# A change to a kernel

A Trainium2 kernel in raw Bass. Each change is traced through the code before it is run; then its result is given, and at the end why.

## The inputs

From the reference program:

~~~python
D_MODEL = 1024
BATCH = 1
SEQ = 256
DEPTH = 2
N_A_LAYERS = DEPTH // 2
N_B_LAYERS = DEPTH - N_A_LAYERS
CONV_WIDTH = 3
D_FF = 2816
N_HEADS = 8
QK_NOPE_DIM = 128
QK_ROPE_DIM = 64
V_HEAD_DIM = 128
Q_LORA_RANK = 512
KV_LORA_RANK = 256
ROPE_THETA = 10000.0
RMS_EPS = 1e-6
Q_BLOCK = 128
DEPTH_2 = 1
GRID_W = 64
CTX_LEN = 256
N_MIXERS = 3
EPS = 1e-6
D_FF_2 = 4 * D_MODEL
N_DIRS = 2
GLA_HEADS = 4
GLA_DK = D_MODEL // 2
GLA_DV = D_MODEL
GLA_HK = GLA_DK // GLA_HEADS
GLA_HV = GLA_DV // GLA_HEADS
GLA_IN = 2 * GLA_DK + 2 * GLA_DV
GLA_GATE_RANK = 16
GLA_TAU = 16.0
GLA_CHUNK = 64
MLSTM_HEADS = 4
MLSTM_INNER = 2 * D_MODEL
MLSTM_HD = MLSTM_INNER // MLSTM_HEADS
MLSTM_QKV_BLOCK = 4
MLSTM_N_BLOCKS = MLSTM_INNER // MLSTM_QKV_BLOCK
MLSTM_CONV = 4
MLSTM_CHUNK = 64
POOL_WINDOWS = (2, 4, 8, 16)
POOL_GROUP = D_MODEL // len(POOL_WINDOWS)
_drawn_inputs = setup_inputs
def setup_inputs(seed=0):
    out = dict(first_inputs(seed))
    for name, value in second_inputs(seed + 1).items():
        if name != "x":
            out[name + "_2"] = value
    return out
def setup_inputs(seed=0):
    import zlib
    import numpy as np
    out = dict(_drawn_inputs(seed))
    spreads = {}
    factors = {'b_mix_norm': 8.0,
     'b_q_norm': 8.0,
     'kv_in_norm': 8.0,
     'kv_norm': 8.0,
     'ffn_norm': 3.268,
     'final_norm': 2.715,
     'ada_b_2': 3.254,
     'norm1_g_2': 6.989,
     'norm2_g_2': 19.681,
     'gla_b_a_2': 6.241,
     'gla_g_head_2': 8.0,
     'final_g_2': 7.732}
    for name, (base, spread) in spreads.items():
        noise = np.random.default_rng([zlib.crc32(name.encode()), seed]).standard_normal(out[name].shape)
        drawn = base * np.exp(spread * noise) if base else spread * noise
        out[name] = jnp.asarray(drawn.astype(out[name].dtype))
    for name, factor in factors.items():
        out[name] = (out[name] * factor).astype(out[name].dtype)
    return out
~~~

## The kernel

This version passes the check below. Parts that the changes do not touch are left out, as marked.

~~~python
from contextlib import ExitStack, contextmanager
import numpy as np
import concourse.bass as bass
from concourse import mybir
F32 = mybir.dt.float32
F32R = mybir.dt.float32r
ALU = mybir.AluOpType
ACT = mybir.ActivationFunctionType
AX = mybir.AxisListType
P = 128
T = 256
D = 1024
DC = D // P
# ... lines 14 to 20 left out
CH = 64
MC = 4096 // P
EPS = 1e-6
# ... lines 24 to 26 left out
RING = 4
LEAD = 3
# ... lines 29 to 38 stand in the diff
          ("gla_r", 8), ("gla_out", DC), ("mlp_up", MC), ("mlp_down", MC)]
UNITS = sum(n for _, n in PHASES)
ADA_TILES = 6 * DC
BEFORE_MLP = DC + 2 * FC + DC
PHASE_AT = {name: sum(n for _, n in PHASES[:i]) for i, (name, _) in enumerate(PHASES)}
# ... lines 44 to 51 stand in the diff
    late = iter([*range(2 * DC, 3 * DC), *range(4 * DC, 5 * DC)])
# ... lines 53 to 62 left out
ORDER = stream_order()
POSITIONS = len(ORDER)
POS = [p for p, (kind, _) in enumerate(ORDER) if kind == "w"]
SIDE_TILES = [*range(DC, 2 * DC), *range(3 * DC, 4 * DC)]
# ... lines 67 to 70 left out
VEC = {}
# ... lines 72 to 76 left out
NVEC = sum(n for _, n in VEC.values())
# ... lines 78 to 81 left out
NCST = sum(n for _, n in CST.values())
# ... lines 83 to 99 left out
    def take(self, sem, by=1):
        self.n[sem.name] = self.n.get(sem.name, 0) + by
        self.eng.wait_ge(sem, self.value(sem))
    def sig(self, ins, sem, by=1):
        self.n[sem.name] = self.n.get(sem.name, 0) + by
        ins.then_inc(sem, by)
# ... lines 106 to 119 left out
def at(t, k):
    return t[:, k * T:(k + 1) * T] if isinstance(k, int) else t[:, bass.ds(k * T, T)]
def ctx_chunks(beside, m):
    return [k for k in range(DC) if max(k - 1, 0) == m] if beside else []
def program(nc, stream, xT, ctxT, vec, cst, rot, wa2, crow, out):
    ctx = ExitStack()
    def sb(name, cols, dt=F32, stack=ctx, rows=P):
        return stack.enter_context(nc.sbuf_tensor(name, [rows, cols], dt))
    with ctx:
        raw = sb("raw", RING * D)
        whi = sb("whi", RING * D, F32R)
        wlo = sb("wlo", RING * D, F32R)
        h = sb("h", DC * T)
        vt = sb("vt", NVEC)
        ct = sb("ct", NCST)
# ... lines 135 to 137 left out
        rstd = sb("rstd", T)
        root = sb("root", T)
        ssum = sb("ssum", 2 * T)
        sq = sb("sq", 2 * T)
        mod = sb("mod", 64)
        gmod = sb("gmod", 3 * DC)
        moda = sb("moda", 64)
        spare = sb("spare", 8)
        cr = sb("cr", D)
        ee = sb("ee", 4 * GH)
        state = sb("state", 2 * GH * T)
        stage = ExitStack()
        x2 = sb("x2", 2 * DC * T, F32R, stage)
        xhi, xlo = x2[:, 0:DC * T], x2[:, DC * T:2 * DC * T]
        stage.close()
        stage = ExitStack()
# ... lines 154 to 156 left out
        stage = ExitStack()
# ... lines 158 to 164 left out
        stage = ExitStack()
        sb("mixer_held", DC * T, F32, stage)
        x_sq = sb("x_sq", DC * T, F32, stage)
        stage.close()
        EARLY = 2 * HEADS * T + HEADS * T + HP * T + HEADS * T + 2 * T + 2 * D + 4 * RQ * T + 4 * RK * T + 6 * T + 3 * 3 * P + 24
        stage = ExitStack()
        sb("down_held", 2 * FC * T + 4 * (T + 2) + 8 * T, F32, stage)
        side = sb("side", SIDE * D, F32, stage)
        stage.close()
        stage = ExitStack()
# ... lines 175 to 200 left out
        stage = ExitStack()
# ... lines 202 to 205 left out
        zhi = sb("zhi", DC * T, F32R, stage)
        zlo = sb("zlo", DC * T, F32R, stage)
        stage.close()
        stage = ExitStack()
# ... lines 210 to 231 left out
        stage = ExitStack()
        m2 = sb("m2", 2 * MC * T, F32R, stage)
# ... lines 234 to 244 stand in the diff
                named[name] = ctx.enter_context(nc.semaphore(name))
            return named[name]
        raw_ready = [ev(f"raw_ready{i}") for i in range(RING)]
        side_ready = [ev(f"side_ready{i}") for i in range(SIDE)]
        side_done = ev("side_done")
        hi_ready = ev("hi_ready")
        slots_done = ev("slots_done")
        pe_units = ev("pe_units")
        tile_read = ev("tile_read")
        xhi_ready = ev("xhi_ready")
        x_ready = ev("x_ready")
# ... lines 256 to 258 left out
        root_ready = ev("root_ready")
        rstd_ready = ev("rstd_ready")
# ... lines 261 to 264 left out
        y_f32 = ev("y_f32")
# ... lines 266 to 269 left out
        def col(name, k=0):
            return vt[:, VEC[name][0] + k:VEC[name][0] + k + 1]
        def vt_col(k):
            return vt[:, k:k + 1] if isinstance(k, int) else vt[:, bass.ds(k, 1)]
        def cst_of(name):
            return ct[:, CST[name][0]:CST[name][0] + CST[name][1]]
# ... lines 276 to 283 stand in the diff
            def load_group(first, done):
                for j in range(RING):
# ... lines 286 to 311 stand in the diff
                for p in range(first, last):
                    load_next(p)
                    kind, u = ORDER[p]
                    if kind == "w" and u in SIDE_BEHIND:
                        s = SIDE_BEHIND[u]
                        if s >= SIDE:
                            sp.wait_ge(side_done, s - SIDE + 1)
# ... lines 319 to 331 left out
            for n, (first, last) in enumerate(OUT_PARTS):
                sp.wait_ge(ev("out_chunk"), n + 1)
                sp.dma_start(out[:, first * T:last * T], h[:, first * T:last * T]).then_inc(ev("stored"), 16)
            sp.wait_ge(ev("stored"), 16 * len(OUT_PARTS))
        @block.gpsimd
        def _(pool):
            pool.wait_ge(pe_units, PHASE_AT["dkv"])
            pool.memset(kr[P // 2:P, 0:T], 0.0).then_inc(ev("key_zeros"), 1)
            pool.memset(kr[0:P // 2, T:2 * T], 0.0).then_inc(ev("key_zeros"), 1)
            pool.wait_ge(ev("first_stat"), 1)
# ... lines 342 to 345 left out
        def _(pe):
            c = Counts(pe)
            tile = [0]
            tiles_per = [0]
# ... lines 350 to 356 stand in the diff
                per = c.per.get("unit", 0)
                pos, step = c.position(u, per)
                if per and u >= PHASE_AT["mlp_down"]:
                    pos, step = POS[u + per] - per, per
                pe.wait_ge(slots_done, c.i * step + (pos + 1) if step else pos + 1)
                c.n["unit"] = u + 1
                return u % RING
            def halves_of(both, k):
                return both[:, :].rearrange("p (s n) -> p s n", s=2)[:, :, k * T:(k + 1) * T]
            def units(n, K, hi, lo, sizes=(BLK,), lag=RING, chunks=None, then=None, after=0, final=None, both=None):
# ... lines 367 to 385 left out
                for j in range(begin, n):
                    slot = slot_of_next_unit()
                    for b in range(sizes[j % len(sizes)]):
# ... lines 389 to 395 stand in the diff
                        if final is not None and k >= K - LATE and (k == K - 1 or blk < K):
# ... lines 397 to 448 left out
            def column_stat(last_square):
                c.n["root_ready"] = c.n.get("stat_ready", 0)
                c.again(root_ready)
                c.take(ssum_ready, 7)
                for tk in range(2):
                    pe.matmul(COLS[:, tk:tk + 1], ssum[:, tk * P:(tk + 1) * P], ones[:, 0:1], start=(tk == 0), stop=False)
                pe.wait_ge(ev(last_square), 1)
                for tk in range(2):
                    last = pe.matmul(COLS[:, tk:tk + 1], sq[:, T + tk * P:T + (tk + 1) * P], ones[:, 0:1], start=False,
                                     stop=(tk == 1))
                c.sig(last, stat_ready)
            def spread():
                pe.wait_ge(rstd_ready, c.n["stat_ready"])
                for tk in range(2):
                    last = pe.matmul(STAT[:, tk * P:(tk + 1) * P], factors[:, tk:tk + 1].to_broadcast([P, P]), ident,
                                     start=True, stop=True)
# ... lines 465 to 476 stand in the diff
# ... lines 477 to 621 left out
            def exponents(d, m):
# ... lines 623 to 633 left out
                if d:
                    pe.wait_ge(ev("factors"), 1)
                pe.matmul(STAT[:, T + 2 * n:T + 2 * n + 2], gates, cst_of("halves")[:, 2 * d:2 * d + 2], start=True, stop=True)\
                    .then_inc(ev("expo"), 1)
            def ctx_state(d):
# ... lines 639 to 641 left out
                pe.wait_ge(ev("factors"), 2)
                keys = ck if d else kt
                for m in range(GH):
                    dst = ps[STATE_BANKS[d][m // 2]][:, m % 2 * T:(m % 2 + 1) * T]
# ... lines 646 to 652 left out
            c.n["root_ready"] = c.n["stat_ready"]
            c.again(root_ready)
# ... lines 655 to 661 stand in the diff
            units(2, DC, xhi, xlo)
# ... lines 663 to 755 left out
# ... lines 756 to 771 stand in the diff
            units(4, MC, mhi, mlo, lag=2, both=m2)
            units(4, MC, mhi, mlo, lag=2)
# ... lines 774 to 776 left out
        def _(act):
            c = Counts(act)
            def settled():
                act.wait_ge(ev("tables"), 16)
            def hi(n=1):
                for _ in range(n):
                    u = c.n.get("hi_ready", 0)
                    if u >= UNITS:
                        return
                    s = u % RING
# ... lines 787 to 793 stand in the diff
                    if u >= RING:
                        act.wait_ge(pe_units, c.value(hi_ready, 1 - RING))
                    c.sig(act.activation(whi[:, s * D:(s + 1) * D], raw[:, r * D:(r + 1) * D], ACT.Copy), hi_ready)
# ... lines 797 to 814 left out
            def ffn_up(conv):
                base = VEC[conv][0]
                def steps(i, first):
                    for j in range(4):
# ... lines 819 to 833 left out
                        c.sig(act.activation(at(cv, j), U[:, j * (T + 2) + 2:(j + 1) * (T + 2)], ACT.Copy,
                                             scale=vt_col(i * 12 + (base + 3 * j + 2))), tap_ready)
# ... lines 836 to 840 left out
                c.sig(act.activation(at(sil, 1), at(cv, 2), ACT.Silu), sil_ready)
                act.activation(spare[:, 0:1], ones[:, 0:1], ACT.Sqrt)
# ... lines 843 to 848 stand in the diff
                    per[xhi_ready] = 4
                def four(i):
                    for m in range(4):
                        if not (ahead and i * 4 + m < ahead):
                            hi(units_per)
                        for k in ctx_chunks(beside_ctx, i * 4 + m):
                            c.take(ev("zc_raw"))
# ... lines 856 to 861 stand in the diff
                                                 scale=vt[:, bass.ds(i * 4 + (VEC[gain][0] + m), 1)]), xhi_ready)
# ... lines 863 to 870 stand in the diff
# ... lines 871 to 875 left out
# ... lines 876 to 915 stand in the diff
# ... lines 916 to 930 left out
            act.activation(ksq[:, :], kf[:, :], ACT.Square).then_inc(ev("kv_squares"), 1)
# ... lines 932 to 935 left out
            act.activation(khi[:, :], kf[:, :], ACT.Copy).then_inc(ev("khi_ready"), 1)
# ... lines 937 to 975 left out
            def ctx_square(b):
                half = slice(b * D, (b + 1) * D)
                act.activation(csq_c[:, half], c32[:, half], ACT.Square).then_inc(ev("ctx_squares"), 1)
# ... lines 979 to 985 stand in the diff
# ... lines 986 to 1017 left out
            c.n["tile_read"] += 8 + 4
# ... lines 1019 to 1023 left out
            def modulated(dst, s0, units_after=()):
                for k in range(DC):
                    c.take(a_ready)
                    c.sig(act.activation(at(dst, k), at(a32, k), ACT.Identity, bias=mod[:, s0 + k:s0 + k + 1]), xhi_ready)
                    if k in units_after:
                        hi()
# ... lines 1030 to 1181 left out
            head_root()
# ... lines 1183 to 1197 stand in the diff
                    act.wait_ge(y_ready, BEFORE_MLP + j - 3)
                act.wait_ge(ev("relus"), j + 1)
                c.sig(act.activation(at(ms, j % 4), at(mr, j % 4), ACT.Square), y_f32)
            inner_hi(MC - 1)
            def gained(k):
                act.activation(at(h, k), at(h, k), ACT.Copy, scale=col("g_fin2", k)).then_inc(ev("gained"), 1)
            def mlp_down(first, last=False):
                for m in range(2):
                    hi(4)
                    if last and m == 1:
# ... lines 1208 to 1212 left out
                        act.activation(at(sq, 1), at(h, DC - 1), ACT.Square).then_inc(ev("last_square"), 1)
                        act.wait_ge(ev("last_square"), 1)
# ... lines 1215 to 1223 left out
        def _(dve):
            c = Counts(dve)
            tile = [0]
            def lo(n=1):
                for _ in range(n):
                    u = c.n.get("unit", 0)
                    if u >= UNITS:
                        return
                    w = slice(u % RING * D, (u % RING + 1) * D)
                    pos = c.n.get("slots_done", 0)
                    assert ORDER[pos] == ("w", u)
                    r = slice(pos % RING * D, (pos % RING + 1) * D)
                    c.take(hi_ready)
                    c.sig(dve.tensor_tensor(wlo[:, w], raw[:, r], whi[:, w], ALU.subtract), slots_done)
                    c.n["unit"] = u + 1
            def link(ins):
                c.sig(ins, seq_dve)
                c.again(seq_dve)
            def result(n_units, width=T):
# ... lines 1243 to 1249 stand in the diff
                c.sig(dve.tensor_tensor(at(ssum, which), at(ssum, which), at(sq, k % 2), ALU.add), ssum_ready)
            def split_lo(k, gain):
                c.take(xhi_ready)
                c.sig(dve.scalar_tensor_tensor(out=at(xlo, k), in0=at(h, k), scalar=gain, in1=at(xhi, k),
                                               op0=ALU.mult, op1=ALU.subtract), x_ready)
# ... lines 1255 to 1258 left out
            def reciprocal_columns():
                c.take(root_ready)
                c.sig(dve.reciprocal(factors, root[:, 0:2]), rstd_ready)
                c.take(ev("spread"))
# ... lines 1263 to 1275 left out
            def mod_of(first, last, n, scale, gain):
                b = b_ada + first % 48
                link(dve.tensor_tensor(mod[:, first:last], moda[:, first:last], vt[:, b:b + last - first], ALU.add))
                if gain:
                    link(dve.scalar_tensor_tensor(out=gmod[:, n * DC:(n + 1) * DC], in0=mod[:, scale:scale + DC],
                                                  scalar=1.0, in1=vt[:, VEC[gain][0]:VEC[gain][0] + DC], op0=ALU.add,
                                                  op1=ALU.mult))
# ... lines 1283 to 1289 stand in the diff
                    landed = c.i * (16 * step // RING) + landed
                t = first if t is None else t
                dve.wait_ge(raw_ready[pos % RING], landed)
                tile_w = raw[:, pos % RING * D:(pos % RING + 1) * D]
                def into(k):
                    return moda[:, k:k + 1] if isinstance(k, int) else moda[:, bass.ds(k, 1)]
                if not of_tokens:
                    c.sig(dve.scalar_tensor_tensor(out=tile_w, in0=tile_w, scalar=1.0, in1=cr_ctx, op0=ALU.mult,
                                                   op1=ALU.mult, accum_out=into(t + 48)), slots_done)
                    return
                if of_context:
                    c.again(ada_spent)
                    c.sig(dve.scalar_tensor_tensor(out=ada_junk, in0=tile_w, scalar=1.0, in1=cr_ctx, op0=ALU.mult,
                                                   op1=ALU.mult, accum_out=into(t + 48)), ada_spent)
                c.sig(dve.scalar_tensor_tensor(out=tile_w, in0=tile_w, scalar=1.0, in1=cr[:, :], op0=ALU.mult,
                                               op1=ALU.mult, accum_out=into(t)), slots_done)
# ... lines 1306 to 1326 left out
            def ffn_up(conv):
# ... lines 1328 to 1351 left out
                per = {hi_ready: 4, "unit": 4, slots_done: 4, pe_units: 4, tile_read: 4, tap_ready: 4, conv_ready: 4,
                       sil_ready: 2, y_f32: 2, yhi_ready: 2, y_ready: 2, seq_dve: 4}
# ... lines 1354 to 1358 left out
                c.again(seq_dve)
# ... lines 1360 to 1365 stand in the diff
                    clear_sum()
                n = 4 * units_per
                squares = 8 if gained else 4
                per = {hi_ready: n, "unit": n, slots_done: n, pe_units: n, tile_read: 4, sq_ready: squares,
                       ssum_ready: squares}
# ... lines 1371 to 1376 left out
                def four(i):
                    def dots(m):
                        for k, behind in enumerate(ada_ms if ada_from is not None else ()):
                            if behind == m:
                                s = SIDE_TILES.index(ada_from) + k
                                if isinstance(i, int):
                                    side_dot(s + i * len(ada_ms), None, ada_from + k + i * len(ada_ms), ada_ctx)
# ... lines 1384 to 1390 stand in the diff
                            add_square(0)
# ... lines 1392 to 1394 left out
                    for m in range(4):
# ... lines 1396 to 1421 left out
                        if units_per > 1:
                            finish(m)
                            for k in ctx_chunks(beside_ctx, i * 4 + m):
                                c.take(ev("zc_hi"))
                                c.sig(dve.scalar_tensor_tensor(out=at(zlo, k), in0=at(c32, k),
                                                               scalar=mod[:, 6 * DC + k:6 * DC + k + 1],
# ... lines 1428 to 1437 stand in the diff
                    four(0)
# ... lines 1439 to 1442 left out
# ... lines 1443 to 1463 stand in the diff
                    c.take(yhi_ready)
# ... lines 1465 to 1472 stand in the diff
                    c.sig(dve.tensor_tensor(at(sil, 1), result(1), rstd[:, :], ALU.mult), tile_read)
# ... lines 1474 to 1480 stand in the diff
                    c.again(seq_dve)
# ... lines 1482 to 1492 stand in the diff
# ... lines 1493 to 1506 left out
# ... lines 1507 to 1513 stand in the diff
# ... lines 1514 to 1524 left out
            dve.tensor_tensor(klo[:, :], kf[:, :], khi[:, :], ALU.subtract).then_inc(ev("kv_latent"), 1)
# ... lines 1526 to 1550 left out
            c.n["tile_read"] += 4
# ... lines 1552 to 1635 left out
            def modulated(src, g0, s0, lo_dst, units_after=(), factor=rstd[:, :]):
                for k in range(DC + 2):
                    if k < DC:
                        c.sig(dve.scalar_tensor_tensor(out=at(a32, k), in0=at(src, k), scalar=gmod[:, g0 + k:g0 + k + 1],
                                                       in1=factor, op0=ALU.mult, op1=ALU.mult), a_ready)
                    if k >= 2:
                        c.take(xhi_ready)
                        c.sig(dve.scalar_tensor_tensor(out=at(lo_dst, k - 2), in0=at(a32, k - 2),
                                                       scalar=mod[:, s0 + k - 2:s0 + k - 1],
                                                       in1=at(xhi if lo_dst is xlo else zhi, k - 2), op0=ALU.add,
                                                       op1=ALU.subtract), x_ready)
                    if k in units_after:
                        lo()
# ... lines 1649 to 1702 left out
            ctx_keys_at = c.n["tile_read"] + 3
# ... lines 1704 to 1756 left out
            r_tiles = c.n["tile_read"] + 1 + 2 + 1 + GH + GH + 4 + 4
# ... lines 1758 to 1772 left out
            c.n["tile_read"] += tiles_here
# ... lines 1774 to 1777 left out
# ... lines 1778 to 1797 stand in the diff
            c.again(slots_done)
# ... lines 1799 to 1816 left out
            with c.loop(DC // 2 - 1, {hi_ready: 8, "unit": 8, slots_done: 8, pe_units: 8, tile_read: 2, sq_ready: 2,
                                      ssum_ready: 2, seq_dve: 2}) as i:
# ... lines 1819 to 1830 left out
def tiles(w, order=None, pad=0):
    K, M = w.shape[0] // P, w.shape[1] // P
# ... lines 1833 to 1838 left out
def wide(w):
    K, M = w.shape[0] // P, w.shape[1] // 512
# ... lines 1841 to 1868 left out
    weights = blocks.reshape(UNITS, BLK, P, P).transpose(0, 2, 1, 3).reshape(UNITS, P, D)
    ada = a["ada_w_2"][0].T.reshape(ADA_TILES, P, D)
    stream = np.stack([weights[n] if kind == "w" else ada[n] for kind, n in [*ORDER, *(("a", t) for t in SIDE_TILES)]])
# ... lines 1872 to 1874 left out
    vec = np.concatenate([
        columns(a["a_mix_norm"][0], 8), columns(a["ffn_norm"][0], 8), columns(a["kv_in_norm"], 8),
        columns(a["b_mix_norm"][0], 8), columns(a["b_q_norm"][0], 4), columns(a["kv_norm"], 2),
        columns(a["ffn_norm"][1], 8), columns(a["final_norm"], 8), columns(a["norm1_g_2"][0], 8),
        columns(a["norm2_g_2"][0], 8), columns(a["final_g_2"], 8), columns(a["gla_g_head_2"][0].reshape(-1), 8),
        columns(a["gla_b_a_2"][0].reshape(-1), 8), columns(a["ada_b_2"][0], 48), conv(a["a_conv"][0], np.arange(DC)), conv(a["ffn_conv"][0], gu),
# ... lines 1881 to 1885 left out
    eye, half = np.eye(P), P // 2
# ... lines 1887 to 1889 left out
    cst = np.concatenate([one, np.float32(EPS) * one, eye, upper, one, one, upper, lower, lower,
                          lower - eye, from_middle, upper, lower, to_middle, upper - eye,
                          (1 - late)[:, 0:1], one[:, 0:1], late[:, 0:1], one[:, 0:1], one[:, 0:1] - eye[:, 96:97]], 1).astype(np.float32)
# ... lines 1893 to 1903 left out
    crow = np.broadcast_to(np.concatenate([a["c_2"][0], a["c_ctx_2"]])[None, :], (P, 2 * D))
# ... lines 1905 to 1916 left out
~~~

## The check

Each version is built for the chip and then run in the instruction-level simulator with its race detector on. The run must end, and the outputs must be finite and agree with the reference within bounds. A version can fail by a data race, a semaphore race, a deadlock, NaN or inf, wrong values, a read of memory that it has not written, or a refusal by the build. The simulator fills memory that was never written with NaN and refuses most reads of bytes that still belong to an earlier tile. The race detector takes semaphore waits and drains, with what follows from them, as order. Queue order serves between TensorE's matmuls and transposes, except in the row-tile case below; on another engine it does not order a compute instruction's write after an earlier compute instruction's read, whatever the distance. It also counts as data races, when nothing orders them, two engines on one PSUM bank and 32-partition quadrant, reads included; two matmuls from different row tiles of one tiling mode into one bank and quadrant; and two Pool instructions in which different Q7 cores both read or both write the same 16 partitions, the cores being counted from each operand's start partition. A wait on an engine's compute instruction covers its earlier compute instructions. Most reads of SBUF or PSUM bytes last written under another tensor's name are refused, padding included.

## Change 1, to the kernel above

~~~diff
--- before.py
+++ after.py
@@ -29,10 +29,11 @@
 BLK = 8
 LATE = 4
 SIDE = 4
-OUT_PARTS = ((0, 4), (4, 6), (6, 8))
-WARM = 12
+OUT_PARTS = ((0, 2), (2, 4), (4, 6), (6, 8))
+WARM = 11
 TABLES_AT = 12
 GATE_ROWS = 3 * 32 + 2
+FREE_BANK_TILES = 4, 5, 6
 PHASES = [("mix_in", 3 * DC), ("mix_out", DC), ("up0", 2 * FC), ("down0", 3 * DC), ("dkv", 3), ("dq", 4),
           ("ukv", 4), ("uq", 6), ("attn_out", DC), ("up1", 2 * FC), ("down1", 3 * DC),
           ("ctx_gate", 1), ("ctx_k", 4), ("gate", 1), ("gla_q", 4), ("gla_k", 4), ("gla_v", 8), ("ctx_v", 8),
@@ -44,8 +45,9 @@
 assert PHASE_AT["up0"] % RING == 0 and LEAD == RING - 1
 def stream_order():
     after = {}
-    for j in range(DC):
-        after[LEAD + 3 * j + 2] = [j]
+    for j in range(DC - 2):
+        after[3 * j + 10] = [j]
+    after[3 * DC + LEAD - 1] = [DC - 2, DC - 1]
     for u, n in ((PHASE_AT["uq"] + 4, 1), (PHASE_AT["uq"] + 5, 1), (PHASE_AT["attn_out"], 1), (PHASE_AT["attn_out"] + 1, 5)):
         first = sum(len(t) for v, t in after.items() if PHASE_AT["uq"] <= v < u)
         after[u] = list(range(first, first + n))
@@ -234,11 +236,16 @@
         mhi, mlo = m2[:, 0:MC * T], m2[:, MC * T:2 * MC * T]
         mr = sb("mr", 4 * T, F32, stage)
         ms = sb("ms", 4 * T, F32, stage)
+        uhi = sb("uhi", DC * (T + 2), F32R, stage)
+        ulo = sb("ulo", DC * T, F32R, stage)
+        raw_bias = sb("raw_bias", 4, F32, stage)
         stage.close()
         ps = [ctx.enter_context(nc.psum_tensor(f"ps{i}", [P, 512], F32)) for i in range(8)]
         STAT = ps[4]
         VALUE_BANKS = 5, 6, 7, 2
         STATE_BANKS = ((5, 6), (7, 4))
+        def bank_of(t, lag=RING):
+            return ps[t + 1 if t in FREE_BANK_TILES else t % lag]
         named = {}
         def ev(name):
             if name not in named:
@@ -276,8 +283,14 @@
         def rot_of(name):
             return rt_tab[:, ROT[name][0]:ROT[name][0] + ROT[name][1]]
         ones, ident = cst_of("ones"), cst_of("ident")
+        by_chunk = uhi[:, :].rearrange("p (k n) -> p k n", n=T + 2)
+        SHIFT_HI, SHIFT_LO = by_chunk[:, :, T], by_chunk[:, :, T + 1]
         COLS, factors, RSTD = STAT[:, 3 * P:3 * P + 2], spare[:, 4:6], STAT[:, 0:T]
         ada_junk, cr_ctx = state[:, 0:D], state[:, D:2 * D]
+        def by_unit(t):
+            return t[:, :].rearrange("p (u c) -> p u c", u=RING)
+        def two_blocks(n):
+            return slice(2 * n * P, 2 * (n + 1) * P)
         block = ctx.enter_context(nc.Block())
         @block.sync
         def _(sp):
@@ -286,26 +299,28 @@
                     sp.wait_ge(slots_done, done + (j + 1))
                     sp.dma_start(raw[:, j * D:(j + 1) * D], stream[first + j]).then_inc(raw_ready[j], 16)
             def load(p):
-                sp.dma_start(raw[:, p * D:(p + 1) * D], stream[p]).then_inc(raw_ready[p], 16)
-            half = DC * T // 2
-            sp.dma_start(vt[:, :], vec).then_inc(ev("gains"), 16)
-            sp.dma_start(h[:, 0:half], xT[:, 0:half]).then_inc(ev("x_loaded0"), 16)
-            load(0)
-            sp.dma_start(h[:, half:], xT[:, half:]).then_inc(ev("x_loaded1"), 16)
-            load(1)
-            load(2)
-            sp.dma_start(ct[:, :], cst).then_inc(ev("tables"), 16)
-            load(3)
+                sp.dma_start(raw[:, p % RING * D:(p % RING + 1) * D], stream[p]).then_inc(raw_ready[p % RING], 16)
+            for n in range(DC // 2):
+                two = slice(2 * n * T, 2 * (n + 1) * T)
+                sp.dma_start(h[:, two], xT[:, two]).then_inc(ev(f"x_loaded{n}"), 16)
+                if n == 0:
+                    sp.dma_start(vt[:, 0:DC], vec[:, 0:DC]).then_inc(ev("gains"), 16)
+                sp.dma_start(by_unit(side)[:, :, two_blocks(n)], stream[0:RING, :, two_blocks(n)].rearrange("u p c -> p u c"))\
+                    .then_inc(ev(f"first_loaded{n}"), 16)
+            load(RING)
+            load(RING + 1)
+            sp.dma_start(ct[:, 0:P], cst[:, 0:P]).then_inc(ev("tables"), 16)
+            load(RING + 2)
+            load(RING + 3)
+            sp.dma_start(vt[:, DC:], vec[:, DC:]).then_inc(ev("gains"), 16)
             def load_next(p):
                 sp.wait_ge(slots_done, p - RING + 1)
                 sp.dma_start(raw[:, p % RING * D:(p % RING + 1) * D], stream[p]).then_inc(raw_ready[p % RING], 16)
-            load_next(RING)
+            sp.dma_start(cr_ctx, crow[:, D:2 * D]).then_inc(ev("c_loaded"), 16)
             sp.dma_start(cr[:, :], crow[:, 0:D]).then_inc(ev("c_loaded"), 16)
-            sp.dma_start(cr_ctx, crow[:, D:2 * D]).then_inc(ev("c_loaded"), 16)
-            for p in range(RING + 1, 2 * RING):
-                load_next(p)
             with sp.Fori(0, TABLES_AT) as g:
                 load_group(g * RING + 2 * RING, g * RING + RING)
+            sp.dma_start(ct[:, P:], cst[:, P:]).then_inc(ev("tables_late"), 16)
             sp.dma_start(wa2s[:, :], wa2).then_inc(ev("tables_late"), 16)
             sp.dma_start(rt_tab[:, :], rot).then_inc(ev("tables_late"), 16)
             def load_down(first, last):
@@ -350,7 +365,7 @@
             def tile_free(n, lag):
                 if c.i is not None:
                     pe.wait_ge(tile_read, c.i * tiles_per[0] + (n - lag + 1))
-                elif n - lag + 1 > 0:
+                elif n - lag + 1 > 0 and n not in FREE_BANK_TILES:
                     pe.wait_ge(tile_read, n - lag + 1)
             def slot_of_next_unit():
                 u = c.n.get("unit", 0)
@@ -389,7 +404,7 @@
                         t, k = tile[0] + blk // K, blk % K
                         if k == 0:
                             tile_free(t, lag)
-                        dst = ps[t % lag][:, 0:T]
+                        dst = bank_of(t, lag)[:, 0:T]
                         w = slice(slot * D + b * P, slot * D + (b + 1) * P)
                         if chunks is not None and j == 0 and begin == 0:
                             c.take(chunks)
@@ -465,12 +480,41 @@
                 c.sig(last, ev("spread"))
             def first_stat():
                 pe.wait_ge(ev("tables"), 16)
-                pe.wait_ge(ev("x_sums"), 2)
+                pe.wait_ge(ev("x_sums"), 1)
                 stat_of([x_sq[:, 0:T], x_sq[:, T:2 * T]])
+            def first_products(u, n, part):
+                for k in (2 * n, 2 * n + 1):
+                    w = slice(u * D + k * P, u * D + (k + 1) * P)
+                    weights, x = ((whi, xhi), (whi, xlo), (wlo, xhi))[part]
+                    last = pe.matmul(ps[u][:, 0:T], weights[:, w], at(x, k), start=(part == 0 and k == 0),
+                                     stop=(part == 2 and k == DC - 1))
+                return last
+            def first_four_units():
+                c.n["unit"] = RING
+                for n in range(DC // 2 - 1):
+                    pe.wait_ge(ev("first_hi"), n + 1)
+                    for u in range(RING):
+                        first_products(u, n, 0)
+                    c.take(x_ready, 2)
+                    for u in range(RING):
+                        first_products(u, n, 1)
+                    pe.wait_ge(ev("first_lo"), n + 1)
+                    for u in range(RING):
+                        first_products(u, n, 2)
+                pe.wait_ge(hi_ready, RING)
+                c.take(x_ready, 2)
+                pe.wait_ge(slots_done, RING)
+                for u in range(RING):
+                    for part in range(3):
+                        last = first_products(u, DC // 2 - 1, part)
+                    c.sig(last, pe_units)
+                tile[0] = RING
             pe.wait_ge(ev("pads"), 1)
             for _ in range(WARM):
                 pe.matmul(ps[7][:, 0:T], U[:, 0:P], U[:, 0:T], start=True, stop=True)
-            units(3 * DC, DC, xhi, xlo, chunks=x_ready, then=first_stat, after=1)
+            first_four_units()
+            first_stat()
+            units(3 * DC - RING, DC, xhi, xlo)
             units(DC, DC, yhi, ylo, chunks=y_ready)
             units(4, DC, xhi, xlo, chunks=x_ready, then=stat)
             looped(FC // 2 - 1, 4, DC, xhi, xlo)
@@ -655,7 +699,7 @@
             pe.matmul(STAT[:, 0:T], ones, ssum[:, T:2 * T], start=True, stop=False)
             c.sig(pe.matmul(STAT[:, 0:T], cst_of("eps"), ssum[:, 0:T], start=False, stop=True), stat_ready)
             pe.matmul(ps[7][:, 0:T], ones, ssum[:, 0:T], start=True, stop=True).then_inc(ev("first_stat"), 1)
-            pe.wait_ge(ev("tables_late"), 32)
+            pe.wait_ge(ev("tables_late"), 48)
             moving([[(2 * j + b, 0, 2 * j + b == 0, 2 * j + b == DC - 1) for b in range(2)] for j in range(4)], zhi, zlo,
                    {0: lambda: gate_logits(0, 0), 3: lambda: gate_logits(0, 1)}, n_tiles=2)
             units(2, DC, xhi, xlo, chunks=x_ready)
@@ -756,16 +800,33 @@
             gla_out_chunks(2, 4)
             gla_out_chunks(4, 6)
             gla_out_chunks(6, DC)
-            def keep_warm(n):
-                for _ in range(n):
-                    pe.matmul(ps[5][:, 0:T], zhi[:, 0:P], zhi[:, 0:T], start=True, stop=True)
             units(DC - 3, DC, zhi, zlo)
             pe.wait_ge(ev("gla_read"), GH)
-            keep_warm(8)
-            column_stat("n2_square")
-            spread()
-            keep_warm(14)
-            units(MC, DC, xhi, xlo, chunks=x_ready, both=x2)
+            def raw_units(first):
+                pair = [slot_of_next_unit() for _ in range(2)]
+                for j in range(2):
+                    tile_free(tile[0] + j, RING)
+                for k in range(DC):
+                    if first:
+                        c.take(x_ready)
+                    for j, slot in enumerate(pair):
+                        bank = ps[(tile[0] + j) % RING]
+                        w = slice(slot * D + k * P, slot * D + (k + 1) * P)
+                        pe.matmul(bank[:, 0:T + 2], whi[:, w], by_chunk[:, k, :], start=(k == 0), stop=False)
+                        pe.matmul(bank[:, 0:T], whi[:, w], at(ulo, k), start=False, stop=False)
+                        last = pe.matmul(bank[:, 0:T + 2], wlo[:, w], by_chunk[:, k, :], start=False, stop=(k == DC - 1))
+                        if k == DC - 1:
+                            c.sig(last, pe_units)
+                    if first and k == 1:
+                        column_stat("n2_square")
+                    if first and k == 2:
+                        spread()
+                tile[0] += 2
+            pe.wait_ge(ev("shifts"), 1)
+            raw_units(True)
+            raw_units(False)
+            c.take(x_ready, DC)
+            units(MC - 4, DC, xhi, xlo, both=x2)
             c.take(y_ready, MC - LATE)
             c.n["y_ready"] += LATE
             looped(DC // 2 - 1, 8, MC, mhi, mlo, lag=2, final=c.n["y_ready"], both=m2)
@@ -787,7 +848,7 @@
                     pos, step = c.position(u, c.per.get("hi_ready", 0))
                     r = pos % RING
                     assert step % RING == 0
-                    landed = 16 * (pos // RING + 1)
+                    landed = 16 * (pos // RING)
                     if step:
                         landed = c.i * (16 * step // RING) + landed
                     act.wait_ge(raw_ready[r], landed)
@@ -843,6 +904,8 @@
                 c.n["conv_ready"] += 1
                 c.take(y_f32)
                 c.sig(act.activation(at(yhi, FC - 1), at(prod, 1), ACT.Copy), yhi_ready)
+            def raw_hi(k):
+                c.sig(act.activation(by_chunk[:, k, 0:T], at(h, k), ACT.Copy, scale=gmod[:, DC + k:DC + k + 1]), xhi_ready)
             def resid(units_per, gain, gained=None, beside_ctx=False, ahead=0, last_square=None):
                 per = {hi_ready: 4 * units_per, tile_read: 4, sq_ready: 8 if gained else 4}
                 if gain:
@@ -856,6 +919,8 @@
                             c.sig(act.activation(at(zhi, k), at(c32, k), ACT.Identity,
                                                  bias=mod[:, 6 * DC + k:6 * DC + k + 1]), ev("zc_hi"))
                         settled()
+                        if last_square and m == 3 and i == 1:
+                            hi()
                         c.take(tile_read)
                         if gain:
                             c.sig(act.activation(at(xhi, i * 4 + m), at(h, i * 4 + m), ACT.Copy,
@@ -863,8 +928,13 @@
                         if last_square and m == 3 and i == 1:
                             act.wait_ge(ssum_ready, c.value(sq_ready, -1))
                             act.activation(at(sq, 1), at(h, DC - 1), ACT.Square).then_inc(ev(last_square), 1)
+                            raw_hi(DC - 1)
                             continue
                         square(h, i * 4 + m, 0 if gained else m)
+                        if last_square:
+                            raw_hi(i * 4 + m)
+                        if last_square and i == 0 and m == 0:
+                            act.activation(SHIFT_HI, mod[:, 3 * DC:4 * DC], ACT.Copy).then_inc(ev("shift_hi"), 1)
                         if gained:
                             square(h, i * 4 + m, 1, vt_col(i * 4 + (VEC[gained][0] + m)))
                 if ahead or beside_ctx or last_square:
@@ -876,40 +946,45 @@
             act.wait_ge(ev("spare_set"), 1)
             act.activation(spare[:, 0:1], spare[:, 0:1], ACT.Sqrt)
             act.wait_ge(ev("gains"), 16)
-            def first_half(n):
+            for n in range(DC // 2):
                 act.wait_ge(ev(f"x_loaded{n}"), 16)
-                for k in range(4 * n, 4 * n + 4):
+                for k in (2 * n, 2 * n + 1):
                     c.sig(act.activation(at(xhi, k), at(h, k), ACT.Copy, scale=col("g_mix0", k)), xhi_ready)
-            def first_squares(n):
-                half = slice(n * 4 * T, (n + 1) * 4 * T)
-                act.activation(x_sq[:, half], h[:, half], ACT.Square).then_inc(ev("x_squares"), 1)
-            first_half(0)
-            hi()
-            first_half(1)
-            first_squares(0)
-            hi()
-            first_squares(1)
-            hi(2)
+                act.wait_ge(ev(f"first_loaded{n}"), 16)
+                ins = act.activation(by_unit(whi)[:, :, two_blocks(n)], by_unit(side)[:, :, two_blocks(n)], ACT.Copy)
+                if n < DC // 2 - 1:
+                    ins.then_inc(ev("first_hi"), 1)
+                else:
+                    c.sig(ins, hi_ready, RING)
+                two = slice(2 * n * T, 2 * (n + 1) * T)
+                act.activation(x_sq[:, two], h[:, two], ACT.Square).then_inc(ev("x_squares"), 1)
+            hi(3)
             sqrt_stat(D)
             hi()
-            act.wait_ge(ev("c_loaded"), 32)
-            act.activation(cr[:, :], cr[:, :], ACT.Silu)
-            act.activation(cr_ctx, cr_ctx, ACT.Silu).then_inc(ev("c_ready"), 1)
+            act.wait_ge(ev("gains"), 32)
             for i in range(2):
                 def split_hi(j):
                     c.take(y_f32)
                     c.sig(act.activation(at(yhi, i * 4 + j), at(prod, j % 2), ACT.Copy), yhi_ready)
                 for j in range(4):
-                    if i or j:
+                    first, last = i == 0 and j == 0, i == 1 and j == 3
+                    if not first:
                         hi()
                     if j:
                         split_hi(j - 1)
-                    if i or j:
+                    if not (first or last):
                         hi()
+                    if i == 0 and j == 1:
+                        act.wait_ge(ev("c_loaded"), 32)
+                        act.activation(spare[:, 0:1], spare[:, 0:1], ACT.Silu)
                     c.take(u_ready)
                     c.sig(act.activation(at(cv, j), U[:, j * (T + 2) + 2:(j + 1) * (T + 2)], ACT.Copy,
                                          scale=vt_col(i * 12 + (VEC["conv_mix"][0] + 3 * j + 2))), tap_ready)
-                    hi()
+                    if not (first or last):
+                        hi()
+                    if i == 0 and j == 1:
+                        act.activation(cr_ctx, cr_ctx, ACT.Silu).then_inc(ev("c_ready"), 1)
+                        act.activation(cr[:, :], cr[:, :], ACT.Silu)
                 split_hi(3)
             c.n["tile_read"] = 3 * DC
             act.activation(spare[:, 0:1], ones[:, 0:1], ACT.Sqrt)
@@ -979,7 +1054,7 @@
             heads_out(0, (0,))
             hi()
             heads_out(0, (1,))
-            act.wait_ge(ev("tables_late"), 32)
+            act.wait_ge(ev("tables_late"), 48)
             act.activation(eye_r[:, :], ident, ACT.Copy).then_inc(ev("mask_parts"), 1)
             act.activation(mask_r[:, :], rot_of("mask_s"), ACT.Copy).then_inc(ev("mask_parts"), 1)
             hi()
@@ -1183,15 +1258,19 @@
             head_hi(3)
             resid(1, None, last_square="n2_square", ahead=1)
             sqrt_columns(D)
-            modulated(xhi, 3 * DC)
+            act.wait_ge(ev("spread"), 1)
+            act.activation(rstd[:, :], RSTD, ACT.Copy).then_inc(ev("rstd_out"), 1)
+            modulated(xhi, 3 * DC, units_after=(DC - 2,))
             c.n["pe_units"] = UNITS - 2 * MC
             def inner_hi(j):
                 c.again(y_f32)
                 c.sig(act.activation(at(mhi, j), at(ms, j % 4), ACT.Copy), yhi_ready)
             for j in range(MC):
-                hi()
+                if j not in (0, 3):
+                    hi()
                 c.take(tile_read)
-                act.activation(at(mr, j % 4), at(mr, j % 4), ACT.Relu).then_inc(ev("relus"), 1)
+                bias = raw_bias[:, j:j + 1] if j < 4 else 0.0
+                act.activation(at(mr, j % 4), at(mr, j % 4), ACT.Relu, bias=bias).then_inc(ev("relus"), 1)
                 if j:
                     inner_hi(j - 1)
                 if j >= 4:
@@ -1243,7 +1322,7 @@
                 if n_units:
                     c.take(pe_units, n_units)
                 tile[0] += 1
-                return ps[(tile[0] - 1) % RING][:, 0:width]
+                return bank_of(tile[0] - 1)[:, 0:width]
             def add_square(k, which=0):
                 c.take(sq_ready)
                 c.again(ssum_ready)
@@ -1283,7 +1362,7 @@
             def ada_dot(first, t=None, of_context=False, of_tokens=True):
                 pos = c.n.get("slots_done", 0)
                 assert ORDER[pos] == ("a", first)
-                landed = 16 * (pos // RING + 1)
+                landed = 16 * (pos // RING)
                 if c.i is not None:
                     step = c.per["slots_done"]
                     assert step % RING == 0
@@ -1360,6 +1439,10 @@
                 c.sig(tap_zero(3, vt_col(w)), conv_ready)
                 product(1)
                 product_lo(FC - 1, 1)
+            def raw_lo(k):
+                c.take(xhi_ready)
+                c.sig(dve.scalar_tensor_tensor(out=at(ulo, k), in0=at(h, k), scalar=gmod[:, DC + k:DC + k + 1],
+                                               in1=by_chunk[:, k, 0:T], op0=ALU.mult, op1=ALU.subtract), x_ready)
             def resid(units_per, gain, gate=None, gained=False, ada_from=None, ada_ctx=True, beside_ctx=False, ada_ms=(0, 1, 2, 3),
                       ahead=(), last_square=False, last_early=False):
                 if not ahead:
@@ -1384,7 +1467,10 @@
                                 else:
                                     side_dot(s, i, i * len(ada_ms) + (ada_from + k), ada_ctx)
                     def finish(m):
-                        if gain:
+                        if last_square:
+                            add_square(m)
+                            raw_lo(i * 4 + m)
+                        elif gain:
                             split_lo(i * 4 + m, vt_col(i * 4 + (VEC[gain][0] + m)))
                             add_square(m)
                         elif gained:
@@ -1428,10 +1514,14 @@
                                                                in1=at(zhi, k), op0=ALU.add, op1=ALU.subtract),
                                       ev("zc_lo"))
                             continue
-                        if m:
+                        if m or (last_square and i):
                             finish(m - 1)
-                        if m == 3 and not (last_square and i == 1):
+                        if m == 3 and not last_square:
                             finish(3)
+                        if last_square and i == 0 and m == 1:
+                            dve.wait_ge(ev("shift_hi"), 1)
+                            dve.tensor_tensor(SHIFT_LO, mod[:, 3 * DC:4 * DC], SHIFT_HI, ALU.subtract)\
+                                .then_inc(ev("shifts"), 1)
                         if not (ahead and i * 4 + m in ahead):
                             lo()
                 if ahead or beside_ctx or last_square or last_early:
@@ -1443,21 +1533,33 @@
             dve.memset(U[:, :], 0.0).then_inc(ev("pads"), 1)
             dve.memset(spare[:, :], 1.0).then_inc(ev("spare_set"), 1)
             dve.wait_ge(ev("gains"), 16)
-            for k in range(DC):
-                if k % 4 == 0:
-                    dve.wait_ge(ev(f"x_loaded{k // 4}"), 16)
-                split_lo(k, col("g_mix0", k))
-                if k == 3:
-                    lo()
-            lo()
-            dve.wait_ge(ev("x_squares"), 2)
-            for width, n in ((4 * T, 1), (2 * T, 2)):
-                dve.tensor_tensor(x_sq[:, 0:width], x_sq[:, 0:width], x_sq[:, width:2 * width], ALU.add)\
-                    .then_inc(ev("x_sums"), 1)
-                dve.wait_ge(ev("x_sums"), n)
+            for n in range(DC // 2):
+                dve.wait_ge(ev(f"x_loaded{n}"), 16)
+                for k in (2 * n, 2 * n + 1):
+                    split_lo(k, col("g_mix0", k))
+                dve.wait_ge(ev(f"first_loaded{n}"), 16)
+                if n < DC // 2 - 1:
+                    dve.wait_ge(ev("first_hi"), n + 1)
+                else:
+                    c.take(hi_ready, RING)
+                ins = dve.tensor_tensor(by_unit(wlo)[:, :, two_blocks(n)], by_unit(side)[:, :, two_blocks(n)],
+                                        by_unit(whi)[:, :, two_blocks(n)], ALU.subtract)
+                if n < DC // 2 - 1:
+                    ins.then_inc(ev("first_lo"), 1)
+                else:
+                    c.sig(ins, slots_done, RING)
+                if n:
+                    dve.wait_ge(ev("x_squares"), n + 1)
+                    ins = dve.tensor_tensor(x_sq[:, 0:2 * T], x_sq[:, 0:2 * T], x_sq[:, 2 * n * T:2 * (n + 1) * T], ALU.add)
+                    if n < DC // 2 - 1:
+                        link(ins)
+                    else:
+                        ins.then_inc(ev("x_sums"), 1)
+            c.n["unit"] = RING
             dve.wait_ge(ev("tables"), 16)
             lo(2)
             reciprocal_root(rstd)
+            dve.wait_ge(ev("gains"), 32)
             dve.wait_ge(ev("pads"), 1)
             for i in range(2):
                 def split_lo_of(j):
@@ -1465,8 +1567,9 @@
                     c.sig(dve.tensor_tensor(at(ylo, i * 4 + j), at(prod, j % 2), at(yhi, i * 4 + j), ALU.subtract),
                           y_ready)
                 for j in range(4):
+                    first, last = i == 0 and j == 0, i == 1 and j == 3
                     c.sig(dve.tensor_tensor(at(sil, 0), result(1), rstd[:, :], ALU.mult), tile_read)
-                    if i or j:
+                    if not first:
                         lo()
                     if j:
                         split_lo_of(j - 1)
@@ -1474,7 +1577,8 @@
                     c.again(tile_read)
                     c.sig(dve.tensor_tensor(U[:, j * (T + 2) + 2:(j + 1) * (T + 2)], at(sil, 0), at(sil, 1), ALU.mult),
                           u_ready)
-                    lo()
+                    if not last:
+                        lo(2 if first else 1)
                     w = i * 12 + (VEC["conv_mix"][0] + 3 * j)
                     tap_one(j, vt_col(w + 1))
                     c.sig(dve.tensor_tensor(at(prod, j % 2), result(1), rstd[:, :], ALU.mult), tile_read)
@@ -1482,11 +1586,14 @@
                     link(tap_zero(j, vt_col(w)))
                     c.again(tile_read)
                     c.sig(dve.tensor_tensor(at(prod, j % 2), at(prod, j % 2), at(cv, j), ALU.mult), y_f32)
-                    lo()
-                    if not (i or j):
+                    if not (first or last):
+                        lo()
+                    if i == 0 and j == 1:
                         dve.wait_ge(ev("c_ready"), 1)
-                    ada_dot(i * 4 + j, None, of_tokens=False)
+                    if not first:
+                        ada_dot(i * 4 + j - 1, None, of_tokens=False)
                 split_lo_of(3)
+            ada_dot(DC - 1, None, of_tokens=False)
             resid(1, "g_ffn0")
             reciprocal_root(rstd)
             ffn_up("conv0")
@@ -1507,7 +1614,7 @@
             latent_out(at(kf, 1))
             latent_out(at(rt, 0))
             lo(2)
-            dve.wait_ge(ev("tables_late"), 32)
+            dve.wait_ge(ev("tables_late"), 48)
             c.again(tile_read)
             dve.tensor_tensor(at(rt, 3), at(rt, 0), rot_of("sin_k"), ALU.mult).then_inc(ev("key_products"), 1)
             tile[0] += 1
@@ -1778,20 +1885,37 @@
             mod_of(2 * DC, 5 * DC, 1, 4 * DC, "g_n2")
             clear_sum()
             resid(1, None, gate=2 * DC, ahead=(0,), last_square=True)
-            reciprocal_columns()
-            modulated(h, DC, 3 * DC, xlo, factor=RSTD)
+            raw_lo(DC - 1)
+            c.take(root_ready)
+            c.sig(dve.reciprocal(factors, root[:, 0:2]), rstd_ready)
+            c.n["spread"] = 1
+            lo()
+            dve.wait_ge(ev("rstd_out"), 1)
+            def raw_result(j):
+                c.take(pe_units)
+                link(dve.tensor_reduce(raw_bias[:, j:j + 1], ps[j][:, T:T + 2], AX.X, ALU.add))
+                c.sig(dve.tensor_tensor(at(mr, j), ps[j][:, 0:T], rstd[:, :], ALU.mult), tile_read)
+            modulated(h, DC, 3 * DC, xlo, units_after=(6,))
             assert c.n["y_ready"] == BEFORE_MLP
             def inner_lo(j):
                 c.take(yhi_ready)
                 c.sig(dve.tensor_tensor(at(mlo, j), at(ms, j % 4), at(mhi, j), ALU.subtract), y_ready)
-            for j in range(MC):
+            raw_result(0)
+            raw_result(1)
+            lo()
+            inner_lo(0)
+            raw_result(2)
+            raw_result(3)
+            lo()
+            inner_lo(1)
+            ada_dot(5 * DC)
+            inner_lo(2)
+            for j in range(4, MC):
                 c.take(pe_units)
-                if j >= 4:
-                    c.take(y_f32)
+                c.take(y_f32)
                 c.sig(dve.tensor_reduce(at(mr, j % 4), ps[j % 4][:, :].rearrange("p (s n) -> p n s", s=2), AX.X, ALU.add), tile_read)
                 lo()
-                if j:
-                    inner_lo(j - 1)
+                inner_lo(j - 1)
                 if j % 4 == 3:
                     ada_dot(5 * DC + j // 4)
             inner_lo(MC - 1)
~~~

### Trace

1. Hunks in order.
- Constants: `OUT_PARTS` has 4 parts, `WARM` 11, `FREE_BANK_TILES` 4, 5, 6.
- `stream_order`: context tiles move to after units 10, 13, ..., 25, with two after 26.
- Buffers `uhi`, `ulo`, `raw_bias` after `ms`; `bank_of` maps tiles 4, 5, 6 to banks 5, 6, 7; views `by_chunk`, `by_unit`.
- SP: x in four pieces, units 0-3 into `side`, `raw` first filled with positions 4-7; `vt` and `ct` each split over two DMAs.
- PE: `first_four_units`, `raw_units`; `keep_warm` removed.
- ACT and DVE: `landed` lower by 16, new start, moved `hi`/`lo`/`ada_dot`, `raw_hi`, `raw_lo`, `raw_result`, `rstd_out`, `tables_late` 48.

2. Stream order on DVE. After the start, `unit` and `slots_done` are both 4. `lo(2)` gives 4, 5; j=0 gives 6, 7; j=1 gives 8, 9, 10, then `ada_dot(0)`, which stands after unit 10. The middle trip i=1, j=0 gives 17, 18, 19 and tile 3, keyed 19. The last trip gives 26, then tiles 6 and 7, keyed 26. All agree. ACT: 4, then `hi(3)`, `hi()` make 8, six trips of 3 make 26, and the last trip makes 27. Both engines enter `resid` at 27 units.

3. Raw ring. Positions 4-7 go into empty slots 0-3, so position p lands at `16 * (pos // RING)`: p=4 at 16, p=8 at 32. `load_group` starts at position 8 and waits for `slots_done` 5, which follows the read of position 4. Consistent.

4. Is `side` overwritten early by its later use? Its later loads follow `load_next(p)`, which waits for a large `slots_done`. DVE raises that to 4 only on its last read of `side`, after `c.take(hi_ready, RING)` covers ACT's reads. Ordered.

5. First products. For n=0, `first_hi` 1 covers ACT's two `xhi` chunks and the `whi` part; `x_ready` 2 covers `xlo`; `first_lo` 1 covers `wlo`. For n=3, `hi_ready` 4, `x_ready` 8 and `slots_done` 4 serve. Units 0-3 accumulate in banks 0-3, one group per bank. Tiles 4-6 take banks 5-7, whose warm-up writes are PE's own. Tile 7 returns to bank 3 and waits for `tile_read` 4; tile 8 goes to bank 0 and waits for 5. No overlap.

6. Start deadlock? ACT's `hi(3)` for units 4-6 waits for `pe_units` 1, 2, 3, raised without further ACT work. `sqrt_stat` needs `first_stat`, which needs `x_sums` 1; that follows `x_squares` 4, issued earlier. At j=1 ACT issues hi 8, 9, 10 against `pe_units` 5, 6, 7, whose tiles need no read. It moves.

7. `gains`. SP issues `sp.dma_start(vt[:, 0:DC], vec[:, 0:DC]).then_inc(ev("gains"), 16)`, and later `sp.dma_start(vt[:, DC:], vec[:, DC:]).then_inc(ev("gains"), 16)`. What separates them? The DMAs of x, the `first_loaded` pieces, `load(RING)` to `load(RING + 3)` and the table DMA: none of these issues carries a wait, since `load` has no `wait_ge`. SP's first wait comes later, in `load_group`.

8. Who waits? ACT and DVE each have `wait_ge(ev("gains"), 16)`, then read `vt[:, 0:DC]` through `col("g_mix0", k)`. Both DMAs can be in flight during that wait. The Trainium skill's DMA page says a DMA posts its 16 from up to 16 engines that finish independently, that completion is not FIFO per issuing engine, and that two DMAs in flight on one semaphore can fill each other's count. So 16 may be, say, 10 from the first and 6 from the second, with part of the gain columns not landed.

9. Could something else close this? `x_loaded0` is a different DMA and proves nothing about `vt`. `first_loaded0` is issued after the first `vt` DMA, but is waited only after the first `split_lo`. The later wait for 32 is full and sound, but it comes after the reads. The old code had one DMA on `gains`. The other shared counts hold: `c_loaded` is waited only at 32, `tables_late` only at its full 48, and `tables` has one DMA.

10. `ct` split. Only `ct[:, 0:P]`, the `ones`, arrives under `tables`. Whether `sqrt_stat` or `stat_of` reads `eps` earlier than `tables_late` is in left-out lines, so it stays open. The printed `ident` uses follow 48.

11. `c_ready` now follows only `cr_ctx`; the early dots use `of_tokens=False` and read only `cr_ctx`. Later `cr` reads follow later `hi_ready` waits, which cover ACT's earlier instructions.

12. Last residual. DVE's `finish` runs for chunks 0, 1, 2, then with i=1 for 3, 4, 5, 6: `finish(-1)` gives `add_square(-1)`, buffer 1, and `raw_lo(3)`. Seven sums match `c.take(ssum_ready, 7)`; `raw_lo(DC - 1)` makes eight `x_ready`, which `raw_units(True)` takes one by one. `SHIFT_HI` is waited by DVE, `SHIFT_LO` by PE through `shifts`.

13. MLP counts. ACT adds a `hi` in `resid` and one in `modulated`, and drops j=0 and 3. DVE does one `lo` after `rstd_ready`, one in `modulated`, two among the raw results, then 28: 32 as before, with `ada_dot(5 * DC)` after the fourth. With A the first up unit, hi A+4 waits for unit A, which `raw_units(True)` finishes on raw chunks alone; hi A+5 waits for A+2, from `raw_units(False)`. No cycle.

14. Raw result. Each bank holds 258 columns, under 512; the first matmul starts all 258. The two extra columns sum to W times the shift, put in `raw_bias` and waited through `tile_read`. ACT's Relu adds it after DVE scales by `rstd`, so the algebra holds. `rstd_out` orders that copy. The placement of `uhi` against `zhi` and the senders of `out_chunk` lie in left-out lines.

15. Weighing. The counts, banks and algebra close. The `gains` wait at 16 does not: two unordered DMAs can meet it, at the very start and on every build, before any hidden question matters. The same fault could expose unwritten gain columns, but the ambiguous wait itself comes first. The forecast is a semaphore race.

Verdict before the run: it fails with a semaphore race (chance of passing: 24 in 100).

### Result

The version failed with a semaphore race.

~~~text
SemaphoreRace: SP (I-66) increments semaphore 130:gains from 16 to 32 and is not ordered after Activation (I-5404)'s wait for it >= 16, which can be met by SP (I-53) (incremented it to 16) and also by this update: on hardware the wait may pass after either.
~~~

## Trying a fix

Steps 7 and 8 found it: Activation (I-5404) waits for 130:gains at 16, SP (I-53) is the `vt[:, 0:DC]` load, and SP (I-66) is the unordered `vt[:, DC:]` load. Each load needs its own semaphore, and both waits for 32 must follow the second.

~~~diff
--- before.py
+++ after.py
@@ -313,5 +313,5 @@
             load(RING + 2)
             load(RING + 3)
-            sp.dma_start(vt[:, DC:], vec[:, DC:]).then_inc(ev("gains"), 16)
+            sp.dma_start(vt[:, DC:], vec[:, DC:]).then_inc(ev("gains_late"), 16)
             def load_next(p):
                 sp.wait_ge(slots_done, p - RING + 1)
@@ -962,5 +962,5 @@
             sqrt_stat(D)
             hi()
-            act.wait_ge(ev("gains"), 32)
+            act.wait_ge(ev("gains_late"), 16)
             for i in range(2):
                 def split_hi(j):
@@ -1560,5 +1560,5 @@
             lo(2)
             reciprocal_root(rstd)
-            dve.wait_ge(ev("gains"), 32)
+            dve.wait_ge(ev("gains_late"), 16)
             dve.wait_ge(ev("pads"), 1)
             for i in range(2):
~~~

`gains` then has one DMA, so 16 means that `vt[:, 0:DC]` has landed; `gains_late` at 16 covers the rest before the convolution columns are read. The order on SP stays, and one more semaphore is used. The remaining risk is a fault hidden by this one: an early read of `eps` beyond `ct[:, 0:P]`, or a race in the new start, residual or MLP, where left-out lines matter. A pass is more likely than not. Chance of passing: 77 in 100.

The patched version passed the check.

In the patched code `gains` and `gains_late` each have one DMA, so 16 on either names one landed part, and the run reported no fault; the patched version was not run on a chip. Separate semaphores are one cure and not the only one: the second load could also have kept `gains` if it were ordered after both waits for 16, or after the first load's completion. The patch cures the fault, keeps the split load and gives up only one more semaphore. The early `eps` read that the forecast feared rested on left-out lines and did not show. No other printed place needs mending; no hunk is proven alone.

## Why change 1 failed

The deciding rule is that a wait for the count of one DMA in flight is safe only if an increment by another DMA that it did not count is ordered after the wait, or after the increments that it counted. Here neither held. The Trainium skill's DMA page gives the reason on the chip: two DMAs in flight on one semaphore can fill each other's count. A chip could read `vt[:, 0:DC]` before it has landed. Before the change, one DMA on `gains` protected these reads.

The trace in hindsight. Step 8 decided it, on the issue order of step 7.

Step 13 is false where it says hi A+5 waits for "A+2, from `raw_units(False)`". The threshold is `pe_units` A+2, which means that unit A+1 is done, and `raw_units(True)` ends both A and A+1 because `pair` holds two units. Nor does `raw_units(True)` finish on raw chunks alone: `column_stat` and `spread` inside it also wait, for the sums of squares, `n2_square` and `rstd_ready`. None of these needs the later `hi`, so the absence of a cycle stands, provided that the `hi` added in `resid` is for a unit before A+4. Activation issues `n2_square` and `raw_hi(DC - 1)` after that `hi`, so with A+4 there PE and Activation would wait for each other. Its unit number rests on left-out lines, and only the passing run shows that no such cycle exists.

Step 10 left open the early `eps` read, and step 14 the placement of `uhi` and the senders of `out_chunk`, all in left-out lines. The patched version, which changes only the semaphore of the second `vt` load and its two waits, settles them for the simulator. Step 4 leaned on left-out `side` loads. No second fault showed.

To carry over. When a change splits one DMA into several, check whether they share a semaphore and whether any wait asks for less than the total while a later part can be in flight. If so, a partial wait does not identify which part has landed, and each part that is waited for alone needs its own semaphore, unless the later part is ordered after the wait or after the completion of the parts that the wait counts.
